# A change to a kernel

A Trainium2 kernel in raw Bass. Each change is traced through the code before it is run; then its result is given, and at the end why.

## The inputs

From the reference program:

~~~python
D_MODEL = 1024
BATCH = 1
SEQ = 512
DEPTH = 1
DEC_BATCH = 8
DEC_SEQ = 1
PAST_LEN = 4096
PAGE_SIZE = 128
MIX_WIDTH = D_MODEL
GM_WIDTH = MIX_WIDTH // 2
CV_WIDTH = MIX_WIDTH - GM_WIDTH
GM_HEADS = 4
GM_HEAD_DIM = GM_WIDTH // GM_HEADS
CHUNK = 128
CV_GROUPS = 4
CONV_WIDTH = 31
IN_COLS = 2 * GM_WIDTH + 2 * CV_WIDTH
N_MEM = 256
XA_HEADS = 4
XA_HEAD_DIM = D_MODEL // XA_HEADS
N_GROUPS = 4
EXPERTS_PER_GROUP = 8
TOP_K_IN_GROUP = 2
EXPERT_FF = D_MODEL // 4
EPS = 1e-6
kernel_name = "hymba_gmlp_conformer_memxattn_hmoe_step"
~~~

The reference program's inputs, by name, type and shape:

~~~text
x_prompt: float32 [1, 512, 1024]
x_sample: float32 [8, 1, 1024]
mem_prompt: float32 [1, 256, 1024]
cache_conv: float32 [1, 8, 30, 512]
cache_mem_k: float32 [1, 8, 256, 4, 256]
cache_mem_v: float32 [1, 8, 256, 4, 256]
norm_mix_g: float32 [1, 1024]
w_in: float32 [1, 1024, 2048]
gm_ln_g: float32 [1, 4, 128]
gm_ln_b: float32 [1, 4, 128]
gm_ws: float32 [1, 4, 128, 128]
gm_bs: float32 [1, 4, 128]
conv_w: float32 [1, 31, 512]
conv_b: float32 [1, 512]
cv_ln_g: float32 [1, 512]
cv_ln_b: float32 [1, 512]
w_out: float32 [1, 1024, 1024]
norm_mem_g: float32 [1, 1024]
norm_xa_g: float32 [1, 1024]
xa_wq: float32 [1, 1024, 1024]
xa_wk: float32 [1, 1024, 1024]
xa_wv: float32 [1, 1024, 1024]
xa_wo: float32 [1, 1024, 1024]
norm_ffn_g: float32 [1, 1024]
router_g: float32 [1, 1024, 4]
router_g_b: float32 [1, 4]
router_e: float32 [1, 1024, 4, 8]
router_e_b: float32 [1, 4, 8]
exp_w1: float32 [1, 4, 8, 1024, 256]
exp_w3: float32 [1, 4, 8, 1024, 256]
exp_w2: float32 [1, 4, 8, 256, 1024]
final_norm_g: float32 [1024]
~~~

## The kernel

This version passes the check below. Parts that the changes do not touch are left out, as marked.

~~~python
from contextlib import ExitStack
import numpy as np
import concourse.bass as bass
from concourse import mybir
F32 = mybir.dt.float32
F32R = mybir.dt.float32r
I32 = mybir.dt.int32
ALU = mybir.AluOpType
ACT = mybir.ActivationFunctionType
AX_X = mybir.AxisListType.X
P = 128
D = 1024
KT_D = D // P
SEQ = 512
NS = 8
T = SEQ + NS
HT = T // 2
TILES = [(0, P), (P, P), (2 * P, P), (3 * P, P), (SEQ, NS)]
NT = len(TILES)
GM = 512
HEADS = 4
TAPS = 31
PAST = TAPS - 1
MEM = 256
XH_DIM = 256
NG, NE = 4, 8
EXPERTS = NG * NE
FF = 256
EPS = 1e-6
CHUNK = 2048
SLOT_BYTES = 4 * CHUNK
RAW = 4
# ... lines 33 to 36 left out
for _ in range(SINGLES):
# ... lines 38 to 55 left out
    out, at = [], 0
# ... lines 57 to 65 left out
STREAM = ([("x", 0), ("x", 1)] + [("w_in", i) for i in range(8)] + [("mem", 0)]
# ... lines 67 to 70 left out
SLOTS = 8
HOMES = {("wq", 0): 0, ("wq", 1): 1, ("wq", 2): 0, ("wq", 3): 1, ("wo", 0): 0, ("wo", 1): 1, ("wo", 2): 4, ("wo", 3): 5}
HOMES.update({("kc", i): 3 - i % 2 for i in range(8)})
HOMES.update({("vc", i): (4, 5, 6, 0, 1, 7, 3, 2)[i] for i in range(8)})
HOME = [HOMES.get(key, c % RAW) for c, key in enumerate(STREAM)]
BEFORE = [next((b for b in range(c - 1, -1, -1) if HOME[b] == HOME[c]), None) for c in range(len(STREAM))]
AT = {key: c for c, key in enumerate(STREAM)}
WEIGHTS = [key for key in STREAM if key[0][0] == "w"]
# ... lines 79 to 95 left out
ROWS_A = {"mix_g": 0, "mem_g": 8, "xa_g": 16, "ffn_g": 24, "conv_b": 32, "cv_g": 36, "cv_b": 40}
N_ROWS_A = 44
N_ROWS_B = TAPS * 4
def mm_after(n):
    kind, i = WEIGHTS[n]
    return MM_AT[("wo", 2 * i + 1, 1) if kind == "wo" else (kind, 2 * i + 1)] + 1
def trunk_kernel(nc, a, outs):
# ... lines 103 to 106 left out
    with ExitStack() as ctx:
        def sem(name):
            return ctx.enter_context(nc.semaphore(name))
# ... lines 110 to 116 left out
        def at(name, shape, dt, offset):
            return nc.alloc_sbuf_tensor_at(name, shape, dt, offset=offset)
# ... lines 119 to 122 left out
        raw = [at(f"raw{i}", [P, CHUNK], F32, o) for i, o in enumerate(raw_at)]
        hl_at = [room(2 * SLOT_BYTES) for _ in range(2)]
        w_h = [at(f"w_h{i}", [P, CHUNK], F32R, o) for i, o in enumerate(hl_at)]
        w_l = [at(f"w_l{i}", [P, CHUNK], F32R, o + SLOT_BYTES) for i, o in enumerate(hl_at)]
        ROW = 4 * T
        xh_at, xl_at, x_at, ch_at, cl_at = (room(8 * ROW) for _ in range(5))
        xT = at("xT", [P, 8, T], F32, x_at)
        xH = at("xH", [P, 8, T], F32R, xh_at)
        xL = at("xL", [P, 8, T], F32R, xl_at)
# ... lines 132 to 140 left out
        ones = sb("ones", [P, P])
# ... lines 142 to 148 left out
        cols_a = sb("cols_a", [P, N_ROWS_A])
# ... lines 150 to 178 left out
        tok_ss = sb("tok_ss", [P, NT])
        diag = at("diag", [P, NT, P], F32, z_at)
# ... lines 181 to 183 left out
        cHf = at("cHf", [P, 8, T], F32, ch_at)
        cLf = at("cLf", [P, 8, T], F32, cl_at)
        dw = [at(f"dw{i}", [P, 2, TAPS, BAND], F32, o) for i, o in enumerate((extra_at, v_at))]
        conv_sq = at("conv_sq", [P, 4, T], F32, ch_at + 4 * ROW)
        rows_a = at("rows_a", [N_ROWS_A, P], F32, glu_at)
        rows_b = at("rows_b", [N_ROWS_B, P], F32, glu_at + 512)
        xs_rows = at("xs_rows", [NS, D], F32, cl_at)
# ... lines 191 to 194 left out
        v_tok = at("v_tok", [P, 4, GM], F32, ch_at + 4 * ROW)
# ... lines 196 to 200 left out
        raw += [at(f"raw{RAW + i}", [P, CHUNK], F32, o) for i, o in enumerate((ch_at, ch_at + SLOT_BYTES, kT_at, extra_at))]
        pT = at("pT", [P, HEADS, 2, SEQ], F32, cl_at)
        q_s = at("q_s", [NS, D], F32, z_at)
        o_s = [at(f"o_s{g}", [P, D], F32, cl_at + 4096 * g) for g in range(2)]
        ttr_out = at("ttr_out", [P, MEM], F32, s_at)
        s_p = at("s_p", [NS * HEADS, MEM], F32, s_at + 1024)
# ... lines 207 to 212 stand in the diff
        def route(name, shape, dt=F32):
            o = r_at[0]
            r_at[0] += (4 * int(np.prod(shape[1:])) + 31) // 32 * 32
            assert r_at[0] <= kT_at
            return at(name, shape, dt, o)
        r_bias = route("r_bias", [P, NG + EXPERTS])
        logits = route("logits", [P, NT, NG + EXPERTS])
# ... lines 220 to 222 left out
        g_ex = route("g_ex", [P, NT, NG])
        g_sum = route("g_sum", [P, NT])
        g_sel = route("g_sel", [P, NT, NG])
        e_all = route("e_all", [P, NT, NG, NE])
# ... lines 227 to 283 left out
        yo = [at(f"yo{i}", [P, D], F32, e_at[4] + 4096 * i) for i in range(NT)]
        sq_junk = at("sq_junk", [P, D], F32, e_at[4] + 4096 * NT)
# ... lines 286 to 289 left out
        landed = [sem(f"landed{i}") for i in range(SLOTS)]
# ... lines 291 to 294 left out
        dve_made = sem("dve_made")
        h_ready = sem("h_ready")
        l_ready = sem("l_ready")
        mm_ready = sem("mm_ready")
        mm_used = sem("mm_used")
        tv_ready = sem("tv_ready")
# ... lines 301 to 303 left out
        own = sem("own")
        xh_ready = sem("xh_ready")
        xl_ready = sem("xl_ready")
        sq_ready = sem("sq_ready")
# ... lines 308 to 313 stand in the diff
        rs_ready = sem("rs_ready")
        z_act = sem("z_act")
        glu_ready = sem("glu_ready")
# ... lines 317 to 349 left out
        r_w_in = sem("r_w_in")
        rg_ready = sem("rg_ready")
# ... lines 352 to 397 left out
        y_root = sem("y_root")
        y_out = [sem(f"y_out{i}") for i in range(NT)]
        y_saved = sem("y_saved")
# ... lines 401 to 409 stand in the diff
        w1 = a["exp_w1"][0].rearrange("g e (p k) f -> (g e) p (k f)", k=KT_D)
        w3 = a["exp_w3"][0].rearrange("g e (p k) f -> (g e) p (k f)", k=KT_D)
        w2 = a["exp_w2"][0].rearrange("g e (p k) f -> (g e) p (k f)", k=2)
        def values_done(eng, i):
            eng.wait_ge(tv_ready, TV_AT[f"or{i // 4}{i % 4 // 2}"] + 1)
        block = ctx.enter_context(nc.Block())
        @block.sync
        def _(sp):
            def load(c):
                kind, i = STREAM[c]
                slot = raw[HOME[c]]
                if BEFORE[c] is None:
                    if HOME[c] in (4, 5, 6):
                        sp.wait_ge(mm_ready, MM_AT[("score", 3)] + 1)
                    if HOME[c] == 7:
                        sp.wait_ge(kc_done, 6)
                else:
                    was, wi = STREAM[BEFORE[c]]
# ... lines 428 to 434 stand in the diff
                    elif was == "kc":
                        sp.wait_ge(kc_done, wi + 1)
                    elif was == "vc":
                        values_done(sp, wi)
                    else:
                        sp.wait_ge(l_ready, W_AT[(was, wi)] + 1)
                if kind == "x":
                    src = a["x_prompt"][0].rearrange("(c t p) d -> c p t d", c=2, p=P)[i]
                elif kind == "mem":
                    src = a["mem_prompt"][0].rearrange("(t p) d -> p t d", p=P)
                elif kind in ("kc", "vc"):
                    h, g = (i // 2, i % 2) if kind == "kc" else (i % 4, i // 4)
                    src = a["cache_mem_k" if kind == "kc" else "cache_mem_v"][0, 4 * g:4 * g + 4, :, h, :].rearrange(
                        "s (t p) d -> p (s t) d", p=P)
                else:
                    col = W_IN_COLS[i] if kind == "w_in" else 256 * i
                    src = SOURCE[kind][:, col:col + 256].rearrange("(k p) n -> p k n", p=P)
                w = src.shape[2]
                dst = slot[:].rearrange("p (t w) -> p t w", w=w)
                if kind == "w_out":
                    sp.dma_start(dst[:, 0:4, :], src[:, 0:4, :]).then_inc(landed[HOME[c]], 16)
# ... lines 456 to 461 stand in the diff
                load(c)
                if c == 3:
                    sp.dma_start(ws_rows[:], a["gm_ws"][0].rearrange("h i j -> i h j")).then_inc(rows_in, 16)
                    sp.dma_start(cache_rows[:], a["cache_conv"][0].rearrange("(c s) k w -> (s k) c w", c=2)).then_inc(rows_in, 16)
                    for dst, src in ((bs_all[:], a["gm_bs"]), (ln_g[:].rearrange("p (h c) -> p h c", h=HEADS), a["gm_ln_g"]),
                                     (ln_b[:].rearrange("p (h c) -> p h c", h=HEADS), a["gm_ln_b"])):
                        sp.dma_start(dst, src[0:1].broadcast_to([P, HEADS, P])).then_inc(consts_in, 16)
                    sp.dma_start(ws00[:], a["gm_ws"][0:1, :, 0, 0].broadcast_to([P, HEADS]),
# ... lines 470 to 491 left out
            def load_gate_up(s, e):
                dst = w13[s][:].rearrange("p w k f -> p w (k f)")
                for n, src in enumerate((w1, w3)):
                    sp.dma_start(dst[:, n:n + 1, :], src[bass.ds(e, 1)].rearrange("o p f -> p o f")).then_inc(w13_in[s], 16)
# ... lines 496 to 503 left out
            sp.wait_ge(mm_ready, MM_AT[("wo", 5, 1)] + 1)
            load_down(1, 1)
            sp.wait_ge(mm_ready, len(MM_ORDER))
# ... lines 507 to 540 left out
            for t, (t0, n) in enumerate(TILES):
                sp.dma_start(yr[t][0:n], rows[t0:t0 + n]).then_inc(yr_in[t], 16)
            for t, (t0, n) in enumerate(TILES):
                sp.wait_ge(y_out[t], 1)
                dst = y_prompt[0, t0:t0 + n, :] if t < 4 else y_sample[:, 0, :]
                sp.dma_start(dst, yo[t][0:n]).then_inc(y_saved, 16)
# ... lines 547 to 554 left out
        def _(act):
            for name, key in (("mix_g", "norm_mix_g"), ("mem_g", "norm_mem_g"), ("xa_g", "norm_xa_g"),
                              ("ffn_g", "norm_ffn_g"), ("conv_b", "conv_b"), ("cv_g", "cv_ln_g"), ("cv_b", "cv_ln_b")):
                if key in ("conv_b", "cv_ln_g", "cv_ln_b"):
                    src = a[key][0].rearrange("(c r q) -> r c q", c=4, r=4)
                    dst = rows_a[ROWS_A[name]:ROWS_A[name] + 4, :].rearrange("r (c q) -> r c q", c=4)
                else:
                    src = a[key][0].rearrange("(r p) -> r p", p=P)
                    dst = rows_a[ROWS_A[name]:ROWS_A[name] + src.shape[0], :]
                act.dma_start(dst, src).then_inc(params_in, 16)
            act.dma_start(rows_b[:], a["conv_w"][0].rearrange("k (i p) -> (k i) p", p=P)).then_inc(params_in, 16)
            act.dma_start(xs_rows[:], a["x_sample"][:, 0, :]).then_inc(params_in, 16)
# ... lines 567 to 572 left out
            def split_h(n):
                slot = raw_in(act, WEIGHTS[n])
                if n >= 2:
                    act.wait_ge(mm_ready, mm_after(n - 2))
                act.activation(w_h[n % 2][:], slot[:], ACT.Copy).then_inc(h_ready, 1)
            def square(k, n0):
                if n0 + k >= 2:
                    act.wait_ge(sq_added, n0 + k - 1)
                act.activation(zt[k % 2][:], xT[:, k, :], ACT.Square).then_inc(sq_ready, 1)
            def root(n):
                act.wait_ge(tv_used, TV_AT[("lv1", "rs3")[n]] + 1)
                act.activation(rstd[:], rstd[:], ACT.Sqrt).then_inc(rs_root, 1)
            for j, (t0, n) in enumerate(TILES):
# ... lines 586 to 601 stand in the diff
            for n in range(8):
                if n >= 1:
                    split_h(n + 1)
                for m in (2 * n, 2 * n + 1):
                    if m in (2, 3, 6, 7):
                        g = {2: 0, 3: 1, 6: 2, 7: 3}[m]
                        act.wait_ge(mm_used, MM_AT[("w_in", m)] + 1)
                        act.activation(zt[g % 2][:], zt[g % 2][:], ACT.Sigmoid).then_inc(z_act, 1)
                    if m >= 8:
                        i = m - 8
                        act.wait_ge(mm_used, MM_AT[("w_in", m)] + 1)
                        dst = v_raw[:, i, :] if i < 4 else u_act[:, i - 4, :]
                        act.activation(dst, zt[i % 2][:], ACT.Gelu_apprx_tanh).then_inc(z_act, 1)
# ... lines 615 to 619 left out
            for i in range(4):
                act.wait_ge(tv_ready, TV_AT[f"mem{i}"] + 1)
                src = tv[TV_AT[f"mem{i}"] % 2].rearrange("p (k t) -> p k t", k=2)
                for kk in range(2):
                    k = 2 * i + kk
                    act.activation(xH[:, k, 0:MEM], src[:, kk, :], ACT.Copy,
                                   scale=cols_a[:, ROWS_A["mem_g"] + k:ROWS_A["mem_g"] + k + 1]).then_inc(xh_ready, 1)
            slot = raw_in(act, ("mem", 0))
            for t in range(2):
                if t:
                    act.wait_ge(mem_sq, 1)
                act.activation(mem_junk[:], slot[:, t * D:(t + 1) * D], ACT.Square,
                               accum_out=m_ss[:, t:t + 1]).then_inc(mem_sq, 1)
# ... lines 633 to 636 left out
            for r in range(4):
                act.wait_ge(mm_ready, MM_AT[("conv", r // 2)] + 1)
# ... lines 639 to 645 left out
            for n in range(8, 16):
                split_h(n + 1)
                if n == 9:
                    for h in range(4):
                        act.wait_ge(a_ready, h + 1)
                        act.activation(cH[:, h, :], cLf[:, h, :], ACT.Copy).then_inc(xh_ready, 1)
                    act.wait_ge(tv_used, TV_AT["lm1"] + 1)
                    act.wait_ge(gmv_stored, 32)
                    act.activation(conv_sq[:], conv[:], ACT.Square).then_inc(sq_made, 1)
                if n == 10:
                    root(0)
                if n == 11:
# ... lines 658 to 661 left out
                    for r in range(4):
                        act.wait_ge(conv_out, 4 + r + 1)
                        act.activation(cH[:, 4 + r, :], conv[:, r, :], ACT.Copy).then_inc(xh_ready, 1)
                for t in range(2):
# ... lines 666 to 668 left out
                    act.wait_ge(mm_ready, MM_AT[key] + 1)
                    if n < 12:
                        if h >= 2 and t == 0:
                            act.wait_ge(k_stored[h % 2], 16)
                            act.wait_ge(tv_ready, TV_AT[f"kt{h - 2}"] + 1)
                        dst = zt[h % 2][:, t * XH_DIM:(t + 1) * XH_DIM]
                    else:
                        dst = vm[:, t, h * XH_DIM:(h + 1) * XH_DIM]
                    act.activation(dst, mm[MM_AT[key] % 2][:, 0, 0:MEM], ACT.Copy, scale=m_ss[:, t:t + 1]).then_inc(mm_used, 1)
            act.dma_start(router[:, :, 0:NG], a["router_g"][0].rearrange("(k p) g -> p k g", p=P)).then_inc(r_w_in, 16)
            act.dma_start(router[:, :, NG:], a["router_e"][0].rearrange("(k p) g e -> p k (g e)", p=P)).then_inc(r_w_in, 16)
            for n in range(16, 20):
                split_h(n + 1)
                for k in (2 * (n - 16), 2 * (n - 16) + 1):
                    act.wait_ge(mm_used, MM_AT[("w_out", k)] + 1)
                    act.activation(xH[:, k, :], xT[:, k, :], ACT.Copy,
                                   scale=cols_a[:, ROWS_A["xa_g"] + k:ROWS_A["xa_g"] + k + 1]).then_inc(xh_ready, 1)
                    if k == 0:
# ... lines 687 to 692 stand in the diff
                act.activation(q_s[:, h * XH_DIM:(h + 1) * XH_DIM], src[0:NS, 0:XH_DIM], ACT.Copy).then_inc(ta_used, 1)
            def exps(h):
                act.wait_ge(p_max, h + 1)
# ... lines 696 to 698 left out
                for j in range(4):
                    last = act.activation(probs[h % 2][:, j, :], src[:, j // 2, (j % 2) * MEM:(j % 2 + 1) * MEM],
                                          ACT.Exp, bias=pmax[:, h, j:j + 1], scale=SCALE, accum_out=psum_p[:, h, j:j + 1])
# ... lines 702 to 709 left out
                    src = take(f"pt{h}{t}")
                    act.activation(pT[:, h, t, :], src, ACT.Copy).then_inc(ta_used, 1)
            def values_out(h):
# ... lines 713 to 719 stand in the diff
            exps(0)
            norms(0)
            split_h(23)
# ... lines 723 to 726 left out
            split_h(24)
# ... lines 728 to 733 left out
            split_h(25)
# ... lines 735 to 742 left out
            act.activation(s_p[:], s_p[:], ACT.Exp, bias=s_mx[0:NS * HEADS, 1:2], scale=SCALE,
                           accum_out=s_mx[0:NS * HEADS, 2:3]).then_inc(s_exp, 1)
            act.wait_ge(tv_ready, TV_AT["so"] + 1)
            act.dma_start(gk[:], a["norm_ffn_g"][0].rearrange("(p k) -> p k", k=KT_D)).then_inc(gk_in, 16)
            act.dma_start(fin_g[:], a["final_norm_g"].rearrange("(o d) -> o d", o=1).broadcast_to([P, D])).then_inc(r_in, 16)
            act.dma_start(r_bias[:, 0:NG], a["router_g_b"][0:1, :].broadcast_to([P, NG])).then_inc(r_in, 16)
# ... lines 749 to 757 left out
            for b in range(2):
                src = take(f"lg{b}")
                act.activation(lg_rows[:, b * HT:(b + 1) * HT], src[0:NG + EXPERTS, 0:HT], ACT.Copy).then_inc(ta_used, 1)
            act.wait_ge(tv_used, TV_AT["r2"] + 1)
            act.activation(rs5[:], rs5[:], ACT.Sqrt).then_inc(r_root, 1)
            for j, (t0, n) in enumerate(TILES):
# ... lines 764 to 767 left out
                act.dma_start(x_rows[t0:t0 + n, :], x2[0:n, j, :]).then_inc(x_stored, 16)
# ... lines 769 to 779 left out
            def silu_of(q, j, rs, old=True):
# ... lines 781 to 783 left out
                act.activation(silu[:], mm[0][:, j, 0:FF], ACT.Silu, scale=rs).then_inc(silu_ready, 1)
# ... lines 785 to 806 left out
            for t, (t0, n) in enumerate(TILES):
# ... lines 808 to 810 left out
                act.activation(sq_junk[0:n], x2[0:n, t, :], ACT.Square, accum_out=fin_ss[0:n, t:t + 1]).then_inc(y_sq, 1)
# ... lines 812 to 814 left out
        def _(dve):
# ... lines 816 to 821 left out
            def take(name):
                assert TV_ORDER[tv_n[0]] == name, (name, TV_ORDER[tv_n[0]])
                tv_n[0] += 1
                dve.wait_ge(tv_ready, tv_n[0])
                return tv[(tv_n[0] - 1) % 2]
            def split_l(n):
                dve.wait_ge(h_ready, n + 1)
                slot = raw_in(dve, WEIGHTS[n])
                if n >= 2:
                    dve.wait_ge(mm_ready, mm_after(n - 2))
                dve.tensor_tensor(w_l[n % 2][:], slot[:], w_h[n % 2][:].bitcast(F32), ALU.subtract).then_inc(l_ready, 1)
            def mm_take(key):
                m = MM_AT[key]
                dve.wait_ge(mm_ready, m + 1)
                return mm[m % 2]
            def mean(n):
# ... lines 838 to 843 stand in the diff
            dve.memset(ones[:], 1.0).then_inc(dve_made, 1)
            dve.memset(mv[:], 1.0).then_inc(dve_made, 1)
            dve.memset(rs5[:], 1.0).then_inc(dve_made, 1)
            dve.memset(tok_ss[:], 1.0).then_inc(dve_made, 1)
            for j, (t0, n) in enumerate(TILES):
                if j == NT - 1:
                    src = take("cols_a")
                    dve.tensor_copy(cols_a[:], src[:, 0:N_ROWS_A]).then_inc(tv_used, 1)
                    src = take("cols_b")
                    dve.tensor_copy(cols_b[:].rearrange("p k i -> p (k i)"), src[:, 0:N_ROWS_B]).then_inc(tv_used, 1)
                src = take(f"x{j}")
# ... lines 855 to 860 stand in the diff
            def moving_l(k, n_h, row):
                dve.wait_ge(xh_ready, n_h)
# ... lines 863 to 881 stand in the diff
                    dve.wait_ge(pool_made, 2)
                    link(dve.tensor_reduce(band[:], ident[:].rearrange("p (c m) -> p m c", c=4), AX_X, ALU.add))
                one = band[:].rearrange("p (o m) -> p o m", o=1).broadcast_to([P, TAPS, BAND])
                w = cols_b[:, :, i:i + 1].broadcast_to([P, TAPS, BAND])
                dve.tensor_tensor(dw[i // 2][:, i % 2], one, w, ALU.mult).then_inc(dw_ready, 1)
            def samples_conv(i):
                w = cols_b[:, :, i].rearrange("p (o k) -> p o k", o=1).broadcast_to([P, NS, TAPS])
# ... lines 889 to 892 left out
            def gate(g):
                dve.wait_ge(z_act, g + 1)
                dve.wait_ge(mm_used, MM_AT[("w_in", LINEAR[g])] + 1)
                dve.tensor_tensor(glu[:, g, PAST:PAST + T], glu[:, g, PAST:PAST + T], zt[g % 2][:],
                                  ALU.mult).then_inc(glu_ready, 1)
            LINEAR, GATES = (0, 1, 4, 5), (2, 3, 6, 7)
            for n in range(8):
                if n >= 1:
                    split_l(n + 1)
                for m in (2 * n, 2 * n + 1):
                    src = mm_take(("w_in", m))[:, :, 0:HT]
                    if m in LINEAR:
                        if m == 0:
                            dve.wait_ge(dve_made, 5)
                        dst = glu[:, LINEAR.index(m), PAST:PAST + T]
                    else:
# ... lines 909 to 913 left out
                        dst = zt[c % 2][:]
                    dve.tensor_tensor(dst.rearrange("p (b t) -> p b t", b=2), src, rstd[:], ALU.mult).then_inc(mm_used, 1)
# ... lines 916 to 929 left out
                    if m >= 12:
                        for j in ((0, 1), (2, 3), (4,), ())[m - 12]:
                            t0, n_t = TILES[j]
# ... lines 933 to 941 left out
            dve.tensor_scalar(mv[:, :, :, 1], mv[:, :, :, 1], EPS, None, ALU.add).then_inc(v_mean, 1)
            for i in range(4):
                src = take(f"mem{i}").rearrange("p (k t) -> p k t", k=2)
                for kk in range(2):
                    k = 2 * i + kk
                    dve.wait_ge(xh_ready, 8 + 2 * i + 2)
# ... lines 948 to 953 left out
            for j, (t0, n_t) in enumerate(TILES):
                for h in range(HEADS):
                    row = (v_tok[:, j, :] if j < 4 else v_s[0:n_t])[:, h * P:(h + 1) * P]
# ... lines 957 to 959 left out
            dve.tensor_scalar(m_ss[:], m_ss[:], 1.0 / D, EPS, ALU.mult, ALU.add).then_inc(m_mean, 1)
# ... lines 961 to 967 left out
            def gated_mix(h):
                src = take(f"mix{h}")
                bias = bs_all[:, h:h + 1, :].broadcast_to([P, 4, P])
# ... lines 971 to 977 left out
            def over_rows(x):
                return x.rearrange("p (o t) -> p o t", o=1).broadcast_to([P, 4, HT])
            src = take("cs")[:, 0:4 * NS].rearrange("p (r s) -> p r s", r=4)
            b = ROWS_A["conv_b"]
# ... lines 982 to 988 stand in the diff
                        last = dve.tensor_scalar(vsT[:, h, :], src[:, h * NS:(h + 1) * NS], ws00[:, h:h + 1],
                                                 bs_all[:, h, 0:1], ALU.mult, ALU.add)
# ... lines 991 to 994 left out
                    for b in range(2):
                        src = take(f"lm{b}")
                        part = conv[:, :, b * HT:(b + 1) * HT]
                        dve.scalar_tensor_tensor(part, over_rows(src[:, 0:HT]), -1.0 / GM, part, ALU.mult, ALU.add).then_inc(tv_used, 1)
                if n == 9:
                    for h in range(HEADS):
                        dve.wait_ge(xh_ready, 16 + h + 1)
                        dve.tensor_tensor(cL[:, h, :], cLf[:, h, :], cH[:, h, :].bitcast(F32), ALU.subtract).then_inc(xl_ready, 1)
                if 9 <= n < 13:
                    keys_in(n - 9)
                if n == 9:
                    mean(0)
                    whole = rstd[:].rearrange("p b t -> p (b t)").rearrange("p (o t) -> p o t", o=1).broadcast_to([P, 4, T])
                    dve.tensor_tensor(conv[:], conv[:], whole, ALU.mult).then_inc(conv_norm, 1)
                if n == 12:
                    for i in range(4):
                        dve.wait_ge(xh_ready, 20 + i + 1)
                        dve.tensor_tensor(cL[:, 4 + i, :], conv[:, i, :], cH[:, 4 + i, :].bitcast(F32), ALU.subtract).then_inc(xl_ready, 1)
            dve.wait_ge(mm_used, MM_AT[("w_out", 0)])
            for n in range(16, 20):
                split_l(n + 1)
                for k in (2 * (n - 16), 2 * (n - 16) + 1):
                    src = mm_take(("w_out", k))[:, :, 0:HT]
                    xk = xT[:, k, :].rearrange("p (b t) -> p b t", b=2)
                    dve.tensor_tensor(xk, src, xk, ALU.add).then_inc(mm_used, 1)
# ... lines 1020 to 1030 stand in the diff
            def score_max(h):
                src = mm_take(("score", h))
                link(dve.tensor_reduce(pmax[:, h, :], src[:].rearrange("p b (j m) -> p (b j) m", j=2), AX_X, ALU.max))
# ... lines 1034 to 1038 left out
            def sample_scores(i):
                h, g = i // 2, i % 2
                keys = raw_in(dve, ("kc", i))
# ... lines 1042 to 1055 left out
            def values_low(h):
                m = MM_AT[("pv", h)]
                dve.wait_ge(oh_ready, h + 1)
                dve.tensor_tensor(xL[:, 2 * h:2 * h + 2, 0:SEQ], mm[m % 2][:], xH[:, 2 * h:2 * h + 2, 0:SEQ].bitcast(F32),
                                  ALU.subtract).then_inc(mm_used, 1)
            def residual(k, b):
# ... lines 1062 to 1071 stand in the diff
            queries(3)
            sample_scores(0)
            queries(4)
            split_l(23)
# ... lines 1076 to 1081 left out
            split_l(24)
# ... lines 1083 to 1090 left out
            split_l(25)
# ... lines 1092 to 1118 left out
            dve.tensor_tensor(xL[:, :, SEQ:T], src, xH[:, :, SEQ:T].bitcast(F32), ALU.subtract).then_inc(tv_used, 1)
# ... lines 1120 to 1128 left out
            dve.tensor_scalar(rs5[0:NS, 4:5], src[0:NS, 4:5], 1.0 / D, EPS, ALU.mult, ALU.add).then_inc(tv_used, 1)
# ... lines 1130 to 1144 left out
            dve.tensor_tensor(g_ex[:], g_log, over(g_max[:], NG), ALU.subtract).then_inc(g_dif, 1)
# ... lines 1146 to 1256 left out
            def gate_of(q, j, rs, old=True):
# ... lines 1258 to 1260 left out
                dve.scalar_tensor_tensor(gated[:], mm[0][:, j, FF:2 * FF], rs, silu[:], ALU.mult, ALU.mult).then_inc(gated_ready, 1)
# ... lines 1262 to 1266 left out
            def y_right(q, j, scattered):
# ... lines 1268 to 1270 left out
                dve.tensor_copy(ye[j][:, 512:D], mm[1][:, 1, :]).then_inc(yv_ready, 1)
# ... lines 1272 to 1297 left out
            def mean_square(t):
                n = TILES[t][1]
                dve.wait_ge(y_sq, t + 1)
                dve.tensor_scalar(fin_ss[0:n, t:t + 1], fin_ss[0:n, t:t + 1], 1.0 / D, EPS, ALU.mult, ALU.add).then_inc(y_ms, 1)
# ... lines 1302 to 1311 left out
        def _(pe):
            tv_n, ta_n = [0], [0]
            def open_tv(name):
                assert TV_ORDER[tv_n[0]] == name, (name, TV_ORDER[tv_n[0]])
                if tv_n[0] >= 2:
                    pe.wait_ge(tv_used, tv_n[0] - 1)
                tv_n[0] += 1
                return tv[(tv_n[0] - 1) % 2]
# ... lines 1320 to 1325 left out
            def open_mm(key):
                m = MM_AT[key]
                if m >= 2:
                    pe.wait_ge(mm_used, m - 1)
                return mm[m % 2]
# ... lines 1331 to 1336 left out
            def project(kind, i, mH, mL, ready=None):
                key = (kind, i // 2)
                n = W_AT[key]
                pe.wait_ge(l_ready, n + 1)
                out = open_mm((kind, i))
                wh = w_h[n % 2][:].rearrange("p (k c) -> p k c", k=8)
                wl = w_l[n % 2][:].rearrange("p (k c) -> p k c", k=8)
                c = slice((i % 2) * P, (i % 2 + 1) * P)
                for k in range(8):
                    if ready:
                        ready(k)
                    for b in range(2):
                        tok = slice(b * HT, (b + 1) * HT)
                        last = three(out[:, b, 0:HT], wh[:, k, c], wl[:, k, c], mH[:, k, tok], mL[:, k, tok],
                                     k == 0, k == 7)
                last.then_inc(mm_ready, 1)
            def sums():
                pe.wait_ge(sq_added, 8)
                for b in range(2):
                    out = open_tv(f"rs{2 + b}")
                    pe.matmul(out[:, 0:HT], ones[:], sumsq[:, b * HT:(b + 1) * HT], start=True, stop=True).then_inc(tv_ready, 1)
            pe.wait_ge(pool_made, 2)
            pe.wait_ge(dve_made, 1)
            for j, (t0, n) in enumerate(TILES):
                if j == NT - 1:
                    pe.wait_ge(params_in, 16 * 9)
                    out = open_tv("cols_a")
# ... lines 1364 to 1388 stand in the diff
                    for h in range(HEADS):
                        last = turn(out[:, h * P:(h + 1) * P], ws_rows[:, h, :])
                    last.then_inc(tv_ready, 1)
                    pe.wait_ge(rows_in, 32)
                    for c in range(2):
                        out = open_tv(f"cc{c}")
                        for i in range(4):
                            last = turn(out[:, i * 4 * PAST:(i + 1) * 4 * PAST], cache_rows[:, c, i * P:(i + 1) * P], 4 * PAST)
                        last.then_inc(tv_ready, 1)
# ... lines 1398 to 1403 left out
                if m >= 12:
                    if m == 12:
                        pe.wait_ge(z_act, 8)
                    for j in ((0, 1), (2, 3), (4,), ())[m - 12]:
                        t0, n = TILES[j]
                        out = open_tv(f"v{j}")
                        for i in range(4):
                            last = turn(out[0:n, i * P:(i + 1) * P], v_raw[:, i, t0:t0 + n])
                        last.then_inc(tv_ready, 1)
            slot = raw_in(pe, ("mem", 0))
            for i in range(4):
# ... lines 1415 to 1419 left out
                last.then_inc(tv_ready, 1)
            def conv_taps():
# ... lines 1422 to 1424 left out
                for k in range(TAPS):
                    for r in range(4):
# ... lines 1427 to 1430 left out
                        if k == TAPS - 1 and r % 2:
                            last.then_inc(mm_ready, 1)
# ... lines 1433 to 1439 left out
                last.then_inc(tv_ready, 1)
            def channel_sums(name, of):
                for b in range(2):
# ... lines 1443 to 1445 left out
                    last.then_inc(tv_ready, 1)
            def keys_turned(h):
# ... lines 1448 to 1452 left out
                last.then_inc(tv_ready, 1)
            conv_taps()
            pe.wait_ge(tv_used, TV_AT["mem3"] + 1)
            for n in range(8, 16):
                pe.wait_ge(l_ready, n + 1)
                wh = w_h[n % 2][:].rearrange("p (k c) -> p k c", k=8)
                wl = w_l[n % 2][:].rearrange("p (k c) -> p k c", k=8)
                for t in range(2):
# ... lines 1461 to 1465 left out
                    last.then_inc(mm_ready, 1)
                if n == 8:
# ... lines 1468 to 1471 left out
                    last.then_inc(tv_ready, 1)
                    for h in range(HEADS):
# ... lines 1474 to 1477 left out
                        last.then_inc(tv_ready, 1)
# ... lines 1479 to 1487 left out
            for k in range(8):
                project("w_out", k, cH, cL, (lambda kk: pe.wait_ge(xl_ready, 8 + kk + 1)) if k == 0 else None)
# ... lines 1490 to 1533 left out
            def half_of_wo(k, b):
# ... lines 1535 to 1537 left out
                wh = w_h[n % 2][:].rearrange("p (k c) -> p k c", k=8)
                wl = w_l[n % 2][:].rearrange("p (k c) -> p k c", k=8)
                c = slice((k % 2) * P, (k % 2 + 1) * P)
                tok = slice(b * HT, (b + 1) * HT)
# ... lines 1542 to 1730 left out
        def _(pool):
# ... lines 1732 to 1755 left out
            for j, (_, n) in enumerate(TILES):
                row = v_tok[:, j, :] if j < 4 else v_s[0:n]
# ... lines 1758 to 1839 left out
_OUT = [("y_prompt", (1, SEQ, D)), ("y_sample", (NS, 1, D)), ("conv_prompt", (1, 1, PAST, GM)),
        ("conv_sample", (1, NS, PAST, GM)), ("gmv_prompt", (1, 1, P, GM)), ("gmv_sample", (1, NS, 1, GM)),
        ("mem_k_prompt", (1, 1, MEM, HEADS, XH_DIM)), ("mem_v_prompt", (1, 1, MEM, HEADS, XH_DIM))]
def kernel(**inputs):
# ... lines 1844 to 1850 left out
    outs = [nc.dram_tensor(f"out_{name}", shape, F32, kind="ExternalOutput").ap() for name, shape in _OUT]
# ... lines 1852 to 1854 left out
~~~

## The check

Each version is built for the chip and then run in the instruction-level simulator with its race detector on. The run must end, and the outputs must be finite and agree with the reference within bounds. A version can fail by a data race, a semaphore race, a deadlock, NaN or inf, wrong values, a read of memory that it has not written, or a refusal by the build. The simulator fills memory that was never written with NaN and refuses most reads of bytes that still belong to an earlier tile. The race detector takes semaphore waits and drains, with what follows from them, as order. Queue order serves between TensorE's matmuls and transposes, except in the row-tile case below; on another engine it does not order a compute instruction's write after an earlier compute instruction's read, whatever the distance. It also counts as data races, when nothing orders them, two engines on one PSUM bank and 32-partition quadrant, reads included; two matmuls from different row tiles of one tiling mode into one bank and quadrant; and two Pool instructions in which different Q7 cores both read or both write the same 16 partitions, the cores being counted from each operand's start partition. A wait on an engine's compute instruction covers its earlier compute instructions. Most reads of SBUF or PSUM bytes last written under another tensor's name are refused, padding included.

## Change 1, to the kernel above

~~~diff
--- before.py
+++ after.py
@@ -207,6 +207,7 @@
         router = at("router", [P, KT_D, NG + EXPERTS], F32, s_at + 4096)
         lg_rows = at("lg_rows", [NG + EXPERTS, T], F32, ch_at + 20480 + 8192)
         mem_junk = at("mem_junk", [P, D], F32, kT_at + 4096)
+        v_junk = at("v_junk", [P, D], F32, ch_at)
         x2 = at("x2", [P, NT, D], F32, ch_at)
         fin_g = at("fin_g", [P, D], F32, g1_at)
         r_at = [glu_at]
@@ -308,6 +309,7 @@
         sq_added = sem("sq_added")
         rs_root = sem("rs_root")
         tok_sq = sem("tok_sq")
+        tok_sq_v = sem("tok_sq_v")
         tok_ms = sem("tok_ms")
         tok_root = sem("tok_root")
         diag_ready = sem("diag_ready")
@@ -401,9 +403,14 @@
         fg_in = sem("fg_in")
         def raw_in(eng, key):
             c = AT[key]
-            loads = sum(5 if STREAM[i][0] == "w_out" else 1 for i in range(c + 1) if HOME[i] == HOME[c])
+            loads = sum({"w_out": 5, "x": 2}.get(STREAM[i][0], 1) for i in range(c + 1) if HOME[i] == HOME[c])
             eng.wait_ge(landed[HOME[c]], 16 * loads)
             return raw[HOME[c]]
+        def x_row(eng, j):
+            if j == NT - 1:
+                return xs_rows[:]
+            eng.wait_ge(landed[HOME[AT[("x", j // 2)]]], 16 * (j % 2 + 1))
+            return raw[HOME[AT[("x", j // 2)]]][:, (j % 2) * D:(j % 2 + 1) * D]
         w2d = {k: a[k][0] for k in ("w_in", "w_out", "xa_wq", "xa_wk", "xa_wv", "xa_wo")}
         SOURCE = {"w_in": w2d["w_in"], "wk": w2d["xa_wk"], "wv": w2d["xa_wv"], "w_out": w2d["w_out"],
                   "wq": w2d["xa_wq"], "wo": w2d["xa_wo"]}
@@ -428,7 +435,9 @@
                     if was == "x":
                         sp.wait_ge(tv_ready, TV_AT[f"x{2 * wi + 1}"] + 1)
                         sp.wait_ge(ta_ready, TA_AT[f"x{2 * wi + 1}"] + 1)
-                        sp.wait_ge(tok_sq, 2 * wi + 2)
+                        sp.wait_ge(tok_sq, 2 + wi)
+                        if wi == 1:
+                            sp.wait_ge(tok_sq_v, 1)
                     elif was == "mem":
                         sp.wait_ge(tv_ready, TV_AT["mem3"] + 1)
                         sp.wait_ge(mem_sq, 2)
@@ -456,6 +465,9 @@
                     for g in range(4):
                         rows = SOURCE[kind][GM + g * P:GM + (g + 1) * P, col:col + 256].rearrange("(r q) n -> q r n", q=BAND)
                         sp.dma_start(dst[g * BAND:(g + 1) * BAND, 4:8, :], rows).then_inc(landed[HOME[c]], 16)
+                elif kind == "x":
+                    for t in range(2):
+                        sp.dma_start(dst[:, t:t + 1, :], src[:, t:t + 1, :]).then_inc(landed[HOME[c]], 16)
                 else:
                     sp.dma_start(dst, src).then_inc(landed[HOME[c]], 16)
             for c in range(len(STREAM)):
@@ -586,16 +598,16 @@
                 src = take(f"x{j}")
                 act.activation(xT[:, 4:8, t0:t0 + n], src.rearrange("p (k t) -> p k t", k=4)[:, :, 0:n],
                                ACT.Copy).then_inc(ta_used, 1)
+                if j < 3:
+                    row = x_row(act, j)
+                    act.wait_ge(*((tok_sq, j) if j else (dve_made, 4)))
+                    act.activation(mem_junk[:], row, ACT.Square, accum_out=tok_ss[:, j:j + 1]).then_inc(tok_sq, 1)
             split_h(0)
             act.wait_ge(tv_used, TV_AT[f"x{NT - 1}"] + 1)
             act.wait_ge(ta_used, NT)
             for k in range(8):
                 act.activation(xH[:, k, :], xT[:, k, :], ACT.Copy,
                                scale=cols_a[:, ROWS_A["mix_g"] + k:ROWS_A["mix_g"] + k + 1]).then_inc(xh_ready, 1)
-            for j, (_, n) in enumerate(TILES):
-                src = xs_rows[:] if j == NT - 1 else raw_in(act, ("x", j // 2))[:, (j % 2) * D:(j % 2 + 1) * D]
-                act.wait_ge(*((tok_sq, j) if j else (dve_made, 4)))
-                act.activation(mem_junk[0:n], src, ACT.Square, accum_out=tok_ss[0:n, j:j + 1]).then_inc(tok_sq, 1)
             act.wait_ge(tok_ms, 1)
             act.activation(tok_ss[:], tok_ss[:], ACT.Sqrt).then_inc(tok_root, 1)
             split_h(1)
@@ -687,6 +699,7 @@
                         for i in range(2):
                             act.wait_ge(k_stored[i], 32)
                     square(k, 0)
+            split_h(21)
             root(1)
             def query_rows_out(h):
                 src = take(f"qs{h}")
@@ -713,7 +726,6 @@
                 m = MM_AT[("pv", h)]
                 act.wait_ge(mm_ready, m + 1)
                 act.activation(xH[:, 2 * h:2 * h + 2, 0:SEQ], mm[m % 2][:], ACT.Copy).then_inc(oh_ready, 1)
-            split_h(21)
             split_h(22)
             act.wait_ge(sq_added, 8)
             query_rows_out(0)
@@ -838,6 +850,8 @@
                 for b in range(2):
                     src = take((f"lv{b}", f"rs{2 + b}")[n])
                     dve.tensor_scalar(rstd[:, b, :], src[:, 0:HT], 1.0 / (GM, D)[n], EPS, ALU.mult, ALU.add).then_inc(tv_used, 1)
+                if n == 0:
+                    split_l(11)
                 dve.wait_ge(rs_root, n + 1)
                 dve.reciprocal(rstd[:], rstd[:]).then_inc(rs_ready, 1)
                 dve.wait_ge(rs_ready, n + 1)
@@ -855,6 +869,18 @@
                 dve.tensor_copy(xT[:, 0:4, t0:t0 + n],
                                 src.rearrange("p (k t) -> p k t", k=4)[:, :, 0:n]).then_inc(tv_used, 1)
             dve.memset(glu[:, :, 0:PAST], 0.0).then_inc(dve_made, 1)
+            for j in (3, 4):
+                n = TILES[j][1]
+                row = x_row(dve, j)
+                if j == 3:
+                    dve.wait_ge(dve_made, 4)
+                else:
+                    dve.wait_ge(tok_sq_v, 1)
+                dve.tensor_tensor_reduce(v_junk[0:n], row, row, 1.0, 0.0, ALU.mult, ALU.add,
+                                         tok_ss[0:n, j:j + 1]).then_inc(tok_sq_v, 1)
+            dve.wait_ge(tok_sq, 3)
+            dve.wait_ge(tok_sq_v, 2)
+            dve.tensor_scalar(tok_ss[:], tok_ss[:], 1.0 / D, EPS, ALU.mult, ALU.add).then_inc(tok_ms, 1)
             split_l(0)
             dve.wait_ge(tv_used, TV_AT[f"x{NT - 1}"] + 1)
             dve.wait_ge(ta_used, NT)
@@ -863,19 +889,19 @@
                 g = ROWS_A[row] + k
                 dve.scalar_tensor_tensor(xL[:, k, :], xT[:, k, :], cols_a[:, g:g + 1], xH[:, k, :].bitcast(F32),
                                          ALU.mult, ALU.subtract).then_inc(xl_ready, 1)
-            for k in range(8):
+            for k in range(5):
                 moving_l(k, k + 1, "mix_g")
-            dve.wait_ge(tok_sq, NT)
-            dve.tensor_scalar(tok_ss[:], tok_ss[:], 1.0 / D, EPS, ALU.mult, ALU.add).then_inc(tok_ms, 1)
             dve.wait_ge(tok_root, 1)
             link(dve.reciprocal(tok_ss[:], tok_ss[:]))
             dve.wait_ge(pool_made, 2)
             for j, (_, n) in enumerate(TILES):
                 dve.tensor_scalar(diag[0:n, j, 0:n], ident[0:n, 0:n], tok_ss[0:n, j:j + 1], None, ALU.mult).then_inc(diag_ready, 1)
-            split_l(1)
+            for k in range(5, 8):
+                moving_l(k, k + 1, "mix_g")
             for b in range(2):
                 src = take(f"rs{b}")
                 dve.tensor_copy(rstd[:, b, :], src[:, 0:HT]).then_inc(tv_used, 1)
+            split_l(1)
             dve.wait_ge(tv_used, TV_AT["rs1"] + 1)
             def tap_weights(i):
                 if i == 0:
@@ -982,7 +1008,8 @@
             bias = cols_a[:, b:b + 4].rearrange("p (r o) -> p r o", o=1).broadcast_to([P, 4, NS])
             dve.tensor_tensor(conv[:, :, SEQ:T], src, bias, ALU.add).then_inc(tv_used, 1)
             for n in range(8, 16):
-                split_l(n + 1)
+                if n != 10:
+                    split_l(n + 1)
                 if n == 8:
                     src = take("vs")
                     for h in range(HEADS):
@@ -1020,11 +1047,13 @@
                     if k:
                         moving_l(k - 1, 24 + k, "xa_g")
             moving_l(7, 32, "xa_g")
+            split_l(21)
             mean(1)
-            dve.wait_ge(r_w_in, 32)
-            fg = cols_a[:, ROWS_A["ffn_g"]:ROWS_A["ffn_g"] + 8].rearrange("p (k o) -> p k o", o=1).broadcast_to(
-                [P, 8, NG + EXPERTS])
-            dve.tensor_tensor(router[:], router[:], fg, ALU.mult).then_inc(rg_ready, 1)
+            def router_scaled():
+                dve.wait_ge(r_w_in, 32)
+                fg = cols_a[:, ROWS_A["ffn_g"]:ROWS_A["ffn_g"] + 8].rearrange("p (k o) -> p k o", o=1).broadcast_to(
+                    [P, 8, NG + EXPERTS])
+                dve.tensor_tensor(router[:], router[:], fg, ALU.mult).then_inc(rg_ready, 1)
             def queries(k):
                 src = mm_take(("wq", k))[:, :, 0:HT]
                 dve.tensor_tensor(qT[:, k, :].rearrange("p (b t) -> p b t", b=2), src, rstd[:], ALU.mult).then_inc(mm_used, 1)
@@ -1062,10 +1091,10 @@
                 src = mm_take(("wo", k, b))[:, 0, 0:HT]
                 xk = xT[:, k, b * HT:(b + 1) * HT]
                 dve.tensor_tensor(xk, src, xk, ALU.add).then_inc(mm_used, 1)
-            split_l(21)
             queries(0)
             queries(1)
             split_l(22)
+            router_scaled()
             queries(2)
             score_max(0)
             score_sums(0)
@@ -1364,25 +1393,50 @@
                     turn(out[:, 0:N_ROWS_A], rows_a[:], N_ROWS_A).then_inc(tv_ready, 1)
                     out = open_tv("cols_b")
                     turn(out[:, 0:N_ROWS_B], rows_b[:], N_ROWS_B).then_inc(tv_ready, 1)
-                src = xs_rows[:] if j == NT - 1 else raw_in(pe, ("x", j // 2))[:, (j % 2) * D:(j % 2 + 1) * D]
+                src = x_row(pe, j)
                 for half, (openb, done) in enumerate(((open_tv, tv_ready), (open_ta, ta_ready))):
                     out = openb(f"x{j}")
                     for k in range(4):
                         c = (4 * half + k) * P
                         last = turn(out[:, k * P:k * P + n], src[:, c:c + P], n)
                     last.then_inc(done, 1)
-            for m in range(16):
-                project("w_in", m, xH, xL, (lambda k: pe.wait_ge(xl_ready, k + 1)) if m == 0 else None)
-                if m == 1:
-                    pe.wait_ge(diag_ready, NT)
-                    for b in range(2):
-                        out = open_tv(f"rs{b}")
-                        for j, (t0, n) in enumerate(TILES):
-                            lo, hi = max(t0, b * HT), min(t0 + n, (b + 1) * HT)
-                            if lo < hi:
-                                last = pe.matmul(out[:, lo - b * HT:hi - b * HT], ones[0:n, :], diag[0:n, j, lo - t0:hi - t0],
-                                                 start=True, stop=True)
-                        last.then_inc(tv_ready, 1)
+            def token_norms():
+                pe.wait_ge(diag_ready, NT)
+                for b in range(2):
+                    out = open_tv(f"rs{b}")
+                    for j, (t0, n) in enumerate(TILES):
+                        lo, hi = max(t0, b * HT), min(t0 + n, (b + 1) * HT)
+                        if lo < hi:
+                            last = pe.matmul(out[:, lo - b * HT:hi - b * HT], ones[0:n, :], diag[0:n, j, lo - t0:hi - t0],
+                                             start=True, stop=True)
+                    last.then_inc(tv_ready, 1)
+            def first_pair():
+                outs = [open_mm(("w_in", m)) for m in range(2)]
+                wh = w_h[0][:].rearrange("p (k c) -> p k c", k=8)
+                wl = w_l[0][:].rearrange("p (k c) -> p k c", k=8)
+                cols = [slice(m * P, (m + 1) * P) for m in range(2)]
+                toks = [slice(b * HT, (b + 1) * HT) for b in range(2)]
+                pe.wait_ge(h_ready, 1)
+                for k in range(8):
+                    pe.wait_ge(xh_ready, k + 1)
+                    for out, c in zip(outs, cols):
+                        for b, tok in enumerate(toks):
+                            pe.matmul(out[:, b, 0:HT], wh[:, k, c], xH[:, k, tok], start=k == 0, stop=False)
+                pe.wait_ge(l_ready, 1)
+                for out, c in zip(outs, cols):
+                    for k in range(8):
+                        for b, tok in enumerate(toks):
+                            pe.matmul(out[:, b, 0:HT], wl[:, k, c], xH[:, k, tok], start=False, stop=False)
+                token_norms()
+                for out, c in zip(outs, cols):
+                    for k in range(8):
+                        pe.wait_ge(xl_ready, k + 1)
+                        for b, tok in enumerate(toks):
+                            last = pe.matmul(out[:, b, 0:HT], wh[:, k, c], xL[:, k, tok], start=False, stop=k == 7)
+                    last.then_inc(mm_ready, 1)
+            first_pair()
+            for m in range(2, 16):
+                project("w_in", m, xH, xL)
                 if m == 3:
                     pe.wait_ge(masked, 1)
                     out = open_tv("ws")
~~~

### Trace

1. Hunks in order.
 - `v_junk`: [P, 1024] F32, 4096 bytes at `ch_at`.
 - New semaphore `tok_sq_v`.
 - `raw_in` counts two loads per "x". New `x_row` waits `landed` for `16 * (j % 2 + 1)`.
 - Reuse of an x slot waits `tok_sq` 2 + wi, plus `tok_sq_v` 1 for wi = 1.
 - Each "x" load becomes two `dma_start` calls on one `landed` semaphore.
 - ACT squares tiles 0 to 2 inside its transpose loop; the old loop goes.
 - `split_h(21)` moves before `root(1)`.
 - `split_l(11)` moves into `mean(0)`, and n = 10 skips its split.
 - DVE squares tiles 3 and 4 and makes `tok_ms` earlier.
 - `moving_l` is split 5 + 3 around `diag`; `split_l(1)` comes later.
 - `split_l(21)` moves earlier, the router scaling later.
 - PE: `x_row`, `token_norms`, and `first_pair` over banks `mm[0]`, `mm[1]`.

2. x loads. STREAM opens with x0, x1, so HOME is 0 and 1. For c = 0, SP issues t = 0 into columns 0:1024 of raw0 and t = 1 into columns 1024:2048. Both end in `.then_inc(landed[HOME[c]], 16)`, that is `landed[0]`. Nothing waits between them, so both are in flight together. x1 does the same on `landed[1]`.

3. Who waits for half of that? `x_row(pe, 0)` waits `landed[0]` >= 16, then PE turns raw0[:, 0:1024]. `x_row(act, 0)` waits >= 16, then squares the same bytes. For j = 1 the wait is 32, which needs both loads in full. For j = 2 the wait is `landed[1]` >= 16, again half. For j = 3 it is 32 on `landed[1]`.
 Can the 16 be met by something other than load t = 0? The Trainium skill, on DMA bandwidth and descriptors, says each participating engine posts its own +1, that completion is not FIFO per issuing engine, and that two DMAs in flight on one semaphore can fill each other's count. Ten increments from t = 0 and six from t = 1 make 16 while partitions of tile 0 are still missing. Both being on the SP queue gives no order. This wait can be met by different increments, and the read behind it is then not ordered after its DMA.

4. Does another wait close it? Before j = 0, PE waits `pool_made` 2 and `dve_made` 1, neither tied to the x loads. ACT's `take("x0")` follows PE's turn, which itself rests on the same 16, and `dve_made` 4 is memsets. Nothing printed forces `landed[0]` to 32 before tile 0 is read.
 Compare other multi-load semaphores in print: `params_in` is waited at 16 * 9, the full total, and `raw_in` for "w_out" waits for all five loads. The partial count is new with this change.

5. Later counts on those slots. w_in 2 reuses slot 0: `raw_in` gives 2 + 1 = 3 loads, 48. Its load waits until `tv_ready` and `ta_ready` for x1 and `tok_sq` 2, all of which follow the wait of 32. So w_in 2 cannot mix in. Slot 1 for w_in 3 waits `tok_sq` 3 and `tok_sq_v` 1, covering tiles 2 and 3. The readers of the old data are covered.

6. Does DVE read `xs_rows` before its DMA lands? `x_row(dve, 4)` waits for nothing. But DVE has run `take("x4")`, and PE had passed `pe.wait_ge(params_in, 16 * 9)` before turning it. The order follows through `tv_ready`.

7. `tok_ss`. The memset is the fourth `dve_made`; ACT waits 4 at j = 0, DVE waits 4 at j = 3. ACT writes columns 0, 1, 2 and DVE columns 3, 4. The scaling waits `tok_sq` 3 and `tok_sq_v` 2, so all five are in. ACT's root waits `tok_ms`. No printed wait asks `tok_sq` for 5 any more. `mem_junk` writes are chained by `tok_sq` j, and the later memory squares come behind `tok_ms`.

8. `v_junk` is only written: two writes chained by `tok_sq_v` 1. Later `cH` writes at `ch_at` follow waits on later DVE work. Whether a tensor in lines 191 to 200 lies there at this time is not printed. `tensor_tensor_reduce` has both inputs in SBUF at the same start partition, so no quadrant mismatch arises; its positional signature is not shown.

9. Does `first_pair` accumulate properly? Its four outputs are (m, b), each in its own half of `mm[m]`; `project` uses the same halves. `start` is k = 0 of the first pass only; the low pass and the xL pass use `start=False`, and the last has `stop` at k = 7. `token_norms` writes `tv` slots, not `mm`. Sums remain wh·xH + wl·xH + wh·xL, the three products.

10. Can the reordering hang? PE waits xh 1..8, `l_ready` 1, then `diag_ready` 5. DVE reaches `diag` after `split_l(0)` and five `moving_l`, which need xh 5, and `tok_root`, which ACT raises after all eight xH. Then `moving_l` 5 to 7 raise xl 8, which PE needs after `token_norms`. DVE takes rs0, rs1, then does `split_l(1)`, and PE's m = 2 needs `l_ready` 2. No cycle.

11. `split_l(11)` inside `mean(0)` at n = 9 needs `h_ready` 12. ACT at n = 10 does `split_h(11)` and only then `root(0)`, so the split precedes the root DVE waits for. Order stays 10, 11, 12. For 21, ACT issues it after `split_h(20)` and before `root(1)`, DVE before `mean(1)`; its wait is the end of w_out 7. That closes. Router scaling now runs after `split_l(22)`; its readers wait on `rg_ready` in lines left out.

12. Weighing. The values, counts and cycles traced hold; the one fault is `landed` >= 16 while two loads raise the same semaphore together. It is met at the very first x tile, on every schedule, since no order exists between those DMAs. The unordered read of raw0 that follows is the same fault seen as a data race, a second possibility; a detector that trusted one queue's order would let it pass. The forecast is a semaphore race at the `x_row` wait for tile 0.

Verdict before the run: it fails with a semaphore race (chance of passing: 13 in 100).

### Result

The version failed with a semaphore race.

~~~text
SemaphoreRace: PE (I-2865) waits for semaphore $100 landed0 >= 16, which can be met by SP (I-226) (incremented it to 16) and also by SP (I-227) (incremented it to 32): on hardware the wait may pass after either.
~~~

## Trying a fix

Steps 2 to 4 already found this fault: PE (I-2865) waits for `landed0` >= 16, while SP (I-226) and SP (I-227) are the halves of x0. The same slip stands on `landed[1]`. A repair can give each half its own semaphore; those of slots 4 and 5 are idle then.

~~~diff
--- before.py
+++ after.py
@@ -404,5 +404,6 @@
         def raw_in(eng, key):
             c = AT[key]
-            loads = sum({"w_out": 5, "x": 2}.get(STREAM[i][0], 1) for i in range(c + 1) if HOME[i] == HOME[c])
+            loads = sum(5 if STREAM[i][0] == "w_out" else 1 for i in range(c + 1) if HOME[i] == HOME[c])
+            loads += HOME[c] in (RAW, RAW + 1)
             eng.wait_ge(landed[HOME[c]], 16 * loads)
             return raw[HOME[c]]
@@ -410,5 +411,5 @@
             if j == NT - 1:
                 return xs_rows[:]
-            eng.wait_ge(landed[HOME[AT[("x", j // 2)]]], 16 * (j % 2 + 1))
+            eng.wait_ge(landed[HOME[AT[("x", j // 2)]] + RAW * (1 - j % 2)], 16)
             return raw[HOME[AT[("x", j // 2)]]][:, (j % 2) * D:(j % 2 + 1) * D]
         w2d = {k: a[k][0] for k in ("w_in", "w_out", "xa_wq", "xa_wk", "xa_wv", "xa_wo")}
@@ -468,5 +469,5 @@
                 elif kind == "x":
                     for t in range(2):
-                        sp.dma_start(dst[:, t:t + 1, :], src[:, t:t + 1, :]).then_inc(landed[HOME[c]], 16)
+                        sp.dma_start(dst[:, t:t + 1, :], src[:, t:t + 1, :]).then_inc(landed[HOME[c] + RAW * (1 - t)], 16)
                 else:
                     sp.dma_start(dst, src).then_inc(landed[HOME[c]], 16)
~~~

Each wait for an x tile now counts one DMA alone. Later loads into slots 0 and 1 follow the waits on the second halves; those into slots 4 and 5 follow `score` 3, long after the first. `raw_in` adds the extra 16 for slots 4 and 5. The risks are a left-out direct wait on `landed`, and a second fault in the reordered splits or in `v_junk`, which the early stop hid. A pass is likelier than not. Chance of passing: 77 in 100.

The patched version passed the check.

The run confirms that the patch cures the fault: the early wait for half an x load stays, and no order is added but that of each read after its own load. The patched version was not run on a chip. Nothing of the change is given up, and no other printed place needs mending. That `landed[4]` and `landed[5]` are idle at the start rested partly on left-out lines. The reordered splits and `v_junk` passed only with everything else.

## Why change 1 failed

Unless another wait closes it, a partial count of DMA increments on a semaphore is sound only if the later increment is ordered after the wait or after the increments that it counted. The Trainium skill's DMA page gives the ground: each participating engine posts its own +1, and completion is not FIFO per issuing engine. On a chip, PE or ACT could thus read rows that have not landed. Before the change, one DMA filled each x slot and `raw_in` waited for it in full.

The trace in hindsight. Steps 2 and 3 decided it, and step 4 rightly ruled out another closing wait.

Step 8 left open what lies at `ch_at` and the signature of `tensor_tensor_reduce`, and step 11 left the readers of `rg_ready` to unseen lines. The patched version keeps all of these, and the check accepts them.

To carry over. When a wait asks for less than the total that the DMAs on its semaphore raise, check whether each DMA left uncounted is ordered after the wait or after the completion of those counted. If it is ordered after neither, the partial count does not show which one landed.
